# A change to a kernel

A Trainium2 kernel in raw Bass. Each change is traced through the code before it is run; then its result is given, and at the end why.

## The inputs

From the reference program:

~~~python
D_MODEL = 1024
BATCH = 1
SEQ = 256
DEPTH = 2
GRID_W = 64
CTX_LEN = 256
N_MIXERS = 4
EPS = 1e-6
ROPE_THETA = 10000.0
Q_BLOCK = 128
FNET_GROUPS = 8
FNET_GROUP_DIM = D_MODEL // FNET_GROUPS
DIFF_HEAD_DIM = 64
DIFF_HEADS = D_MODEL // (2 * DIFF_HEAD_DIM)
HGRN_EXPAND = 128
HGRN_HEADS = D_MODEL // HGRN_EXPAND
HGRN_HEAD_V = D_MODEL // HGRN_HEADS
HGRN_FORGET_DIM = HGRN_HEADS * HGRN_EXPAND
HGRN_CHUNK = 64
GQA_HEAD_DIM = 128
GQA_Q_HEADS = D_MODEL // GQA_HEAD_DIM
GQA_KV_HEADS = 2
GQA_GROUP = GQA_Q_HEADS // GQA_KV_HEADS
D_FF = -(-8 * D_MODEL // (3 * 256)) * 256
N_FNET_LAYERS = len(range(0, DEPTH, N_MIXERS))
N_DIFF_LAYERS = len(range(1, DEPTH, N_MIXERS))
N_HGRN_LAYERS = len(range(2, DEPTH, N_MIXERS))
N_GQA_LAYERS = len(range(3, DEPTH, N_MIXERS))
DEPTH_2 = 1
D_MIX = D_MODEL
D_LRU = D_MIX // 2
LRU_HEADS = 8
LRU_HEAD_DIM = D_LRU // LRU_HEADS
CONV_WIDTH = 4
LRU_C = 8.0
D_GLA = D_MIX - D_LRU
GLA_HEADS = 4
GLA_DV = D_GLA // GLA_HEADS
TOP_K = 2
def setup_inputs(seed=0):
    out = dict(first_inputs(seed))
    for name, value in second_inputs(seed + 1).items():
        if name != "x":
            out[name + "_2"] = value
    return out
def setup_inputs(seed=0):
    import zlib
    import numpy as np
    out = dict(_drawn_inputs(seed))
    spreads = {}
    factors = {'diff_q_gain': 3.458,
     'diff_k_gain': 4.78,
     'lru_br_2': 18.485,
     'lru_bi_2': 3.961,
     'gla_ba_2': 8.0,
     'b_coarse_2': 8.0,
     'b_fine_2': 8.0,
     'diff_subln_gain': 2.671}
    for name, (base, spread) in spreads.items():
        noise = np.random.default_rng([zlib.crc32(name.encode()), seed]).standard_normal(out[name].shape)
        drawn = base * np.exp(spread * noise) if base else spread * noise
        out[name] = __import__('jax').numpy.asarray(drawn.astype(out[name].dtype))
    for name, factor in factors.items():
        out[name] = (out[name] * factor).astype(out[name].dtype)
    return out
~~~

## The kernel

This version passes the check below. Parts that the changes do not touch are left out, as marked.

~~~python
import math
from contextlib import ExitStack
import numpy as np
import concourse.bass as bass
from concourse import mybir
F32 = mybir.dt.float32
F32R = mybir.dt.float32r
I32 = mybir.dt.int32
U32 = mybir.dt.uint32
ALU = mybir.AluOpType
ACT = mybir.ActivationFunctionType
AX = mybir.AxisListType.X
P = 128
D = 1024
KC = 8
# ... lines 16 to 19 left out
NE = 32
NP = NE // 2
EPS = 1e-6
LAM_INIT = 0.8 - 0.6 * math.exp(-0.3 * 1)
BW = 2048
# ... lines 25 to 73 left out
STREAM = [("ada", 0, 0, k) for k in range(6)]
FRONT = {0: [(0, 6), (0, 7)] + [(1, k) for k in range(5)], 1: [(1, k) for k in range(5, 8)], 2: [(2, k) for k in range(5)], 3: [(2, k) for k in range(5, 8)]}
_first = BLK["fin", 0, 0]
for _m, _t in enumerate(SPLIT):
    STREAM.append(_t)
    if 1 <= _m - _first <= 24:
        STREAM.append(("ada", 1) + divmod(_m - _first - 1, 8))
    if _t[0] == "fnet":
        STREAM += [("ada", 0, s, k) for s, k in FRONT.get(_t[1], ())]
    for _after, _s, _ks in ((("din", DIN[1]), 0, range(3)), (("din", DIN[2]), 0, (3,)), (("din", DIN[3]), 0, (4,)), (("din", DIN[4]), 0, (5,)),
# ... lines 84 to 86 left out
        if _t == _after:
            STREAM += [("ada", 2, _s, k) for k in _ks]
NPRE = len(STREAM)
MOE = []
for _p in range(NP + 1):
    if _p < NP:
# ... lines 93 to 95 left out
STREAM += MOE
PLACE = {t: n for n, t in enumerate(STREAM)}
NBLK = len(STREAM)
# ... lines 99 to 105 left out
class Signal:
    def __init__(self, sem, events):
        self.sem, self.value, self.count, self.total = sem, {}, 0, len(events)
# ... lines 109 to 111 left out
    def at(self, *name):
        return self.sem, self.value[name]
    def up(self, *name):
        self.count += 1
        assert self.value[name] == self.count, name
        return self.sem, 1
    def end(self):
        return self.sem, self.total
class Chain:
    def __init__(self, sem):
        self.sem, self.count = sem, 0
    def up(self):
        self.count += 1
        return self.sem, 1
    def now(self):
        return self.sem, self.count
def program(nc, wblk, cols_d, cons_d, small_d, wa2_d, xin_d, xnat_d, dft_d, rope_d, out_d):
    ctx = ExitStack()
    with ctx:
        def sb(name, shape, dt=F32):
            return ctx.enter_context(nc.sbuf_tensor(name, shape, dt))
        def sem(name):
            return ctx.enter_context(nc.semaphore(name))
        def signal(name, events):
            return Signal(sem(name), events)
# ... lines 137 to 199 left out
        hM = sb("hTm", [P, KC, L])
# ... lines 201 to 237 left out
            o = s * 48 + chunk6 * 8 + c
            return mod[:, layer, o:o + 1]
        eps = lcol[:, 60:61]
        ident, ones = con("ident"), con("ones")
        LAT, CX = (0, L), (L, L2)
        NORM_N = (L2, L2, L2, L, L, L, L)
        NORM_SQ = (None, chunks(FHID[0]), part(att, 0, KC, L2), part(att, 2048, KC, L), narrow(FHID[1]), sq5, xg[:, 0, :, :])
        NORM_STREAMS = ((LAT, CX), (LAT, CX), (LAT, CX), (LAT,), (LAT,), (LAT,), (LAT,))
        NORM_MOD = ((0, 0), (0, 3), (1, 0), (1, 3), (2, 0), (2, 3), None)
        NORM_GAIN = (("ng", 0), ("ng", 8), ("ng", 16), ("ng", 24), ("gmix", 0), ("gffn", 0), ("gfin", 0))
        NORM_A = {}
        for r in range(6):
            for s in range(len(NORM_STREAMS[r])):
                o = 8 * len(NORM_A)
                NORM_A[r, s] = amod[:, o:o + 8]
        NORM_A[6, 0] = col("gfin", 0, 8)
# ... lines 254 to 259 stand in the diff
        s_tile = [sem(f"tile{t}_landed") for t in range(4)]
        FILL = [14, 7, 8, 9, 10, 11, 12, 13] + [(NPRE + i) % RING for i in range(RING)] + [4, 5, 6]
        slots, landings, uses = {}, {}, {}
        for n in range(NBLK):
            i = n - NPRE
            slot = n % RING if i < 0 else FILL[i % RING2]
            uses[slot] = uses.get(slot, 0) + 1
            slots[n], landings[n] = slot, uses[slot]
        def landed(tag):
            n = PLACE[tag]
            return s_ring[slots[n]], 16 * landings[n]
        def block_of(tag):
            slot = slots[PLACE[tag]]
            if slot == 14:
                return small[:, NSM - 1024:NSM + 1024]
            return ring[:, slot, :] if slot < RING else ring2[:, slot - RING, :] if slot < 13 else flat(tmp)
        s_hi = signal("weights_high", [(m, h) for m in range(len(SPLIT)) for h in range(4)])
        s_lov = signal("weights_low_dve", [(m, h) for m in range(len(SPLIT)) for h in dve_quarters(m)])
        s_log = signal("weights_low_pool", [(m, h) for m in range(len(SPLIT)) for h in pool_quarters(m)])
        def quarter(m, h):
            n = width(SPLIT[m]) // 4
            r = slice(h * n, (h + 1) * n)
            return block_of(SPLIT[m])[:, r], whi[:, m % 2, r], wlo[:, m % 2, r]
        events = []
        for m, t in enumerate(SPLIT):
            if t[0] in ("fnet", "fin"):
                mine = [[t + (0,)], [t + (1,)]]
            elif t[0] == "fout":
                kn = 4 if t[3] < 5 else 2
                mine = [[t[:3] + (4 * t[3] + kk,)] for kk in range(kn)]
                if t[3] == 5:
                    mine[-1:] = [[("fend",) + t[1:3] + (q,)] for q in range(4)]
            elif t[0] == "din" and t[1] < 4:
                mine = [[t + (0,)]]
            elif t[0] == "din":
                mine = [[t + (0,)], [t + (1,)]]
            else:
                mine = [[t]]
            mine[-1].append(("done", m))
            events += mine
        s_wmm = signal("weight_products", events)
        s_cond = signal("conditions_ready", [("c0",), ("c2",)])
        s_zero = signal("cleared", [("cact",), ("eps",), ("pick",), ("lx",), ("sT",)])
        events = []
        for n, (layer, s) in enumerate(SETS):
            mine = [[("sum", n)]] if layer == 1 else [[(n, k)] for k in range(8)]
            mine[-1].append(("rows", n))
            events += mine
        s_adam = signal("ada_products", events)
        s_adv = signal("ada_weighted", [(n, k) for n in (3, 4, 5) for k in range(8)])
        s_arow = signal("ada_rows", [(n,) for n in range(9)])
        s_adat = signal("ada_columns", [(n,) for n in range(9)])
# ... lines 312 to 319 stand in the diff
        s_ny = signal("normed", triples)
        s_nh = signal("normed_high", [t for t in triples if t[0] < 6])
        s_nl = signal("normed_low", [t for t in triples if 1 <= t[0] < 5])
        s_xsum = signal("token_squares", [(t,) for t in range(4)])
        s_xroot = signal("token_roots", [(0,)])
        s_fs = signal("token_waves_scaled", [(t,) for t in range(4)])
        s_a0 = signal("fnet_scales", [(0,)])
        s_d1 = signal("dft_tokens", [(c,) for c in range(KC)])
        s_za = signal("spectrum_scaled_act", [(c,) for c in range(0, KC, 2)])
        s_zv = signal("spectrum_scaled_dve", [(c,) for c in range(1, KC, 2)])
        s_dc = signal("spectrum_shifted", [(c,) for c in range(KC)])
        s_d2 = signal("dft_channels", [(c,) for c in range(KC)])
        s_d2q = signal("dft_sines_kept", [(c,) for c in range(KC)])
        s_d2s = signal("dft_joined", [(c,) for c in range(KC)])
        s_d2h = signal("dft_high", [(c,) for c in range(KC)])
        s_d2l = signal("dft_low", [(c,) for c in range(KC)])
# ... lines 336 to 379 left out
        s_xv = signal("mixer_dve", [("wll",), ("lam",), ("glr",), ("rate",), ("z",), ("gs",), ("cv", 0), ("cv", 1), ("gq",), ("gk",), ("gb",), ("cv", 2), ("cv", 3),
                                    ("gv", 0), ("qd",), ("kd",), ("gv", 1), ("la",), ("st", 0), ("st", 1), ("st", 2), ("u0",), ("u",)]
                      + [("sc", t2, h) for t2 in range(2) for h in range(4)] + [("scan", c) for c in range(4)] + [("ll", c) for c in range(4)]
                      + [("gdiag",), ("gm", 0), ("ml", 0), ("gm", 1), ("ml", 1)])
        s_xg = signal("mixer_pool", [("ke",), ("gx",)] + [("y", c) for c in range(4)] + [("osq", 0), ("osq", 1)])
        s_mxx = signal("mixer_added", [(c,) for c in range(KC)])
        TURN = ((0, 0), (1, 0), (0, 1), (1, 1))
        s_a5 = signal("router_gains", [("gain",), ("rows",), ("const",), ("rstd",)])
        s_cr = signal("router_constant", [("cr",)])
        s_z = signal("tokens_scaled", [(c,) for c in range(KC)])
        s_lg = signal("router_logits", [("lg",)])
        s_htr = signal("tokens_turned", TURN)
        s_hth = signal("tokens_high", TURN)
        s_htl = signal("tokens_low", TURN)
        s_gexp = signal("group_exp", [(t2,) for t2 in range(2)])
        s_texp = signal("top_exp", [(t2,) for t2 in range(2)])
# ... lines 396 to 402 stand in the diff
        r_spp = signal("r_spread", [(p,) for p in range(NP)])
        r_sc = signal("r_scattered", [(p, half) for p in range(NP) for half in range(2)])
        r_sel = signal("r_selected", [(q,) for q in range(8)])
        r_gxv = signal("r_gathered_dve", [(q, j) for q in range(8) for j in (0, 2)])
        r_gxa = signal("r_gathered_act", [(q, j) for q in range(8) for j in (1, 3)])
        r_sil = signal("r_gates", [(p,) for p in range(NP)])
        r_hid = signal("r_hidden", [(p,) for p in range(NP)])
        r_hidT = signal("r_hidden_turned", [(p,) for p in range(NP)])
        r_gw = signal("r_weights", [(p,) for p in range(NP)])
        r_sw = signal("r_weights_turned", [(p,) for p in range(NP)])
        r_gs = signal("r_slot_weights", [(p,) for p in range(NP)])
        r_oh = signal("r_out_high", [(p, half) for p in range(NP) for half in range(2)])
        r_ol = signal("r_out_low", [(p, half) for p in range(NP) for half in range(2)])
        d_dg = signal("d_diagonals", [("dg",)])
        d_bc = signal("d_factors", [("bc",)])
        d_hy = signal("d_normed", [(c,) for c in range(KC)])
# ... lines 419 to 526 left out
        def expert_block(tag):
            return block_of(tag).rearrange("p (k c) -> p k c", k=4)
# ... lines 529 to 534 left out
        def sync(e):
# ... lines 536 to 541 left out
            def room(i):
# ... lines 543 to 545 left out
                elif FILL[i] < RING:
                    used(STREAM[NPRE - RING + i - 8])
                elif i == 1:
                    e.wait_ge(*s_xp.end())
                    e.wait_ge(*s_xa.end())
                    e.wait_ge(*s_xv.end())
                    e.wait_ge(*s_xg.end())
                elif FILL[i] == 4:
                    e.wait_ge(*s_mxx.end())
                    e.wait_ge(*s_htr.end())
            for t in range(4):
                e.dma_start(xnat[:, t, :], xnat_d[:, t, :]).then_inc(s_tile[t], 16)
            for n, tag in enumerate(STREAM):
                i = n - NPRE
                if i >= RING2:
                    e.wait_ge(*s_rel.at(*STREAM[n - RING2]))
                elif i >= 0:
                    room(i)
# ... lines 564 to 586 stand in the diff
                t = e.matmul(bank[SUM_BANK[r]][:, 0:n], ones, NORM_SQ[r][:, c, 0:n], start=c == 0, stop=c == KC - 1)
            if cs[-1] == KC - 1:
                t.then_inc(*s_sum.up(r))
        def pe(e):
            def warm(n, b):
                constants_only(e, n, b)
            def ada_rows(n, ks):
                layer, s = SETS[n]
                for k in ks:
                    tag = ("ada", layer, s, k)
                    w = block_of(tag)
                    e.wait_ge(*landed(tag))
                    if k == 0 and n:
                        e.wait_ge(*s_arow.at(n - 1))
                        if n == 1:
                            e.wait_ge(*s_mod.at(0, 1))
                    for g in range(4):
# ... lines 604 to 622 left out
            def router(cs):
                for c in cs:
                    e.wait_ge(*s_sqv.at(5, c))
# ... lines 626 to 713 left out
            def ffn(layer, around, after_chunk, after_block):
                n = FN[layer]
                H, hsp = FH[layer], FHSP[layer]
                last = len(NORM_STREAMS[2 * layer + 1]) - 1
# ... lines 718 to 722 left out
                for what, k in FIRST_PAIRS:
                    if first[what] is None:
                        first[what] = parts(("fin", layer, what), KC)
                    if what == 0:
                        e.wait_ge(*s_nl.at(2 * layer + 1, k, last))
# ... lines 728 to 751 left out
                for half in range(2):
                    for kb in range(6):
                        kn = 4 if kb < 5 else 2
                        ws = parts(("fout", layer, half, kb), kn)
                        for kk in range(kn):
                            k = 4 * kb + kk
                            e.wait_ge(*s_hpl.at(layer, half, k))
                            hp = [hsp[:, k % NSP[layer], x, 0:n] for x in range(2)]
                            for q in (2, 3, 0, 1) if k == 0 and half == 0 else range(4):
# ... lines 761 to 769 left out
                                t = mm3(bank[(4 * half + q) % 6][:, 0:n], [w[:, kk, q * P:(q + 1) * P] for w in ws], hp, k == 0, k == FC - 1)
# ... lines 771 to 823 left out
            def scores(j):
# ... lines 825 to 828 left out
                elif j >= 2:
                    e.wait_ge(*s_sexp.at(j - 2))
                for c in range(2):
                    pr = slice(64 * c, 64 * c + 64)
# ... lines 833 to 953 left out
            def project(n, ms=range(2)):
# ... lines 955 to 957 left out
                if n >= 3:
# ... lines 959 to 961 left out
                    elif before in (6, 7):
# ... lines 963 to 993 left out
            def states():
# ... lines 995 to 997 left out
                for n in range(3):
                    half = slice(64 * (n % 2), 64 * (n % 2) + 64)
# ... lines 1000 to 1004 left out
            def chunk_scores():
# ... lines 1006 to 1008 left out
                for t2 in range(2):
                    for h in range(4):
                        m, hh = h // 2, h % 2
                        pr = slice(64 * hh, 64 * hh + 64)
# ... lines 1013 to 1017 left out
            def heads(m):
                for hh in range(2):
                    h = 2 * m + hh
                    pr = slice(64 * hh, 64 * hh + 64)
# ... lines 1022 to 1043 left out
            def mixer_out(b, ks):
# ... lines 1045 to 1047 left out
                elif ks[0] == 0:
# ... lines 1049 to 1131 left out
            with e.Else():
                s_sum.count -= 1
                pe_dense(e)
                pe_sums(e, 6)
        def gather(e, q, j):
            e.wait_ge(*r_sel.at(q))
            if q == 0:
                e.wait_ge(*(s_htl.at(1, 0) if j < 2 else s_htl.end()))
            elif j % 2:
                e.wait_ge(*r_hidT.at(2 * (q - 1) + j // 2))
            else:
                e.wait_ge(*r_sw.at(2 * (q - 1) + j // 2))
            for i in range(2):
                c = 4 * (j // 2) + 2 * i + j % 2
                for n in range(4):
                    t = e.matmul(gather_bank(q, j)[:, i * 256:(i + 1) * 256], h2[n % 2][:, n // 2, c * P:(c + 1) * P], Gs[:, q % 2, n // 2, :],
                                 start=n == 0, stop=n == 3)
            t.then_inc(*r_gxp.up(q, j))
        def pe_routed(e):
# ... lines 1151 to 1159 stand in the diff
                            t.then_inc(*s_rel.up(*tags[i]))
            def gate_up(p):
                q, o = p // 2, 128 * (p % 2)
                lhs = lambda k, i: xg[:, q % 2, k, o + 64 * i:o + 64 * i + 64]
                if 1 <= p < 15:
                    e.wait_ge(*r_gxa.at((p + 1) // 2, 1 if p % 2 else 3))
                else:
                    e.wait_ge(*(r_hidT.at(14) if p else r_gxa.at(0, 1)))
                if p == 0:
                    e.wait_ge(*r_gxv.at(0, 0))
                side_by_side(bank[4], p, "eg", 0, 0, lhs, True, False)
                if p % 2 == 0:
                    e.wait_ge(*r_gxv.at(q, 2))
                if p == 0:
                    e.wait_ge(*r_gxa.at(0, 3))
                side_by_side(bank[4], p, "eg", 1, 4, lhs, False, True)
                if 1 <= p < 15:
                    e.wait_ge(*r_gxv.at((p + 1) // 2, 0 if p % 2 else 2))
                elif p:
# ... lines 1179 to 1186 left out
            def spread(p):
                e.wait_ge(*r_gw.at(p))
                for t2 in range(2):
                    t = e.transpose(bank[5][:, t2 * P:(t2 + 1) * P], Gw[:, p % 2, t2, :], ident)
                t.then_inc(*r_spp.up(p))
            def down(p):
                lhs = lambda k, i: hidT[:, p % 2, k, 64 * i:64 * i + 64]
                e.wait_ge(*r_hidT.at(p))
                for half in range(2):
                    if p:
                        e.wait_ge(*r_ol.at(p - 1, half))
                    side_by_side(bank[6 + half], p, "ed", half, 0, lhs, True, True)
            def scatter(p, half):
                e.wait_ge(*r_sw.at(p))
                for part_ in range(2):
                    e.wait_ge(*(r_ol if part_ else r_oh).at(p, half))
                    for c in range(4 * half, 4 * half + 4):
# ... lines 1204 to 1211 stand in the diff
                    gate_up(p)
                if p >= 2:
                    for half in range(2):
                        scatter(p - 2, half)
                if p < NP:
                    turn_h(p)
                    spread(p)
                if 1 <= p <= NP:
                    down(p - 1)
# ... lines 1221 to 1230 stand in the diff
            e.matmul(bank[7][:, 0:L], ones, rst[:, 0, 0:L], start=True, stop=True).then_inc(*d_bc.up("bc"))
            e.wait_ge(*d_hm.end())
            for t2 in range(2):
                e.transpose(bank[4][0:NE, t2 * P:(t2 + 1) * P], comb[:, t2, :], ident).then_inc(*d_ct.up(t2))
            def all_tokens(p, name):
                for kh in range(2):
                    for i in range(2):
                        tag = (name, 2 * p + i, kh)
                        w = expert_block(tag)
                        e.wait_ge(*landed(tag))
                        for kk in range(4):
                            for f in range(4):
                                if kh == 0 and kk == 0:
                                    x = 2 * p + i
                                    if name == "eg":
                                        e.wait_ge(*d_wbc.at(2 * p + 1))
                                        if p:
# ... lines 1248 to 1250 left out
                                t = e.matmul(bank[4 + 2 * i + f // 2][:, (f % 2) * L:(f % 2 + 1) * L], w[:, kk, f * P:(f + 1) * P],
                                             hM[:, 4 * kh + kk, 0:L], start=kh == 0 and kk == 0 and f % 2 == 0, stop=kh == 1 and kk == 3,
                                             skip_group_check=True)
                        t.then_inc(*s_rel.up(*tag))
            def up(p):
                for i in range(2):
                    x = 2 * p + i
                    e.wait_ge(*d_selv.at(x))
                    e.wait_ge(*d_cta.at("comb"))
                    if p:
                        e.wait_ge(*d_hid.at(2 * p - 2, 3))
                    e.matmul(bank[4 + i][:, 0:L], selb[0:NE, :], combT[0:NE, :], start=True, stop=True).then_inc(*d_selp.up(x))
                all_tokens(p, "eg")
                all_tokens(p, "eu")
            def down(p):
                for half in range(2):
                    for i in range(2):
# ... lines 1268 to 1274 stand in the diff
                                    e.wait_ge(*d_hw.at(x, k))
                                t = e.matmul(acc(4 * half + q), w[:, k, q * P:(q + 1) * P], hide[:, p % 2, i, k, :],
                                             start=p == 0 and i == 0 and q % 2 == 0 and k == 0, stop=p == NP - 1 and i == 1 and k == 3,
                                             skip_group_check=True)
                        t.then_inc(*s_rel.up(*tag))
            for p in range(NP + 1):
                if p < NP:
# ... lines 1282 to 1288 stand in the diff
                while at[0] < min(upto, 4 * len(SPLIT)):
                    m, h = divmod(at[0], 4)
                    at[0] += 1
                    w, hi, _ = quarter(m, h)
                    if h == 0:
                        e.wait_ge(*landed(SPLIT[m]))
                        if m >= 2:
                            e.wait_ge(*s_wmm.at("done", m - 2))
                    e.activation(hi, w, ACT.Copy).then_inc(*s_hi.up(m, h))
            def arow_of(i):
                e.wait_ge(*s_adam.at("rows", i))
                if i:
                    e.wait_ge(*s_adat.at(i - 1))
                e.activation(arow[:, :], bank[7][:, :], ACT.Copy).then_inc(*s_arow.up(i))
            def square(r, c, ready):
                n = NORM_N[r]
                ready(c)
                e.activation(NORM_SQ[r][:, c, 0:n], xT[:, c, 0:n], ACT.Square).then_inc(*s_sqa.up(r, c))
            def squares(r, ready, cs):
                for c in cs:
                    square(r, c, ready)
# ... lines 1310 to 1313 left out
            def high(r):
                layer, chunk6 = NORM_MOD[r]
                dst = NORM_DST[r] if r == 5 else NORM_DST[r][0]
                for c in range(KC):
                    for s, (a, b) in enumerate(NORM_STREAMS[r]):
                        if c == 0:
                            e.wait_ge(*modulated(layer, s, chunk6))
                        e.wait_ge(*s_ny.at(r, c, s))
# ... lines 1322 to 1333 left out
            e.wait_ge(*s_xsum.end())
# ... lines 1335 to 1360 left out
            for c in range(KC):
# ... lines 1362 to 1371 left out
                if c >= 4:
                    for a in {4: (0,), 5: (2,), 6: (), 7: (4, 6)}[c]:
                        square(1, a, lambda a: e.wait_ge(*s_fnx.at(a, 1)))
            def ffn(layer, ready, after_norm, after_fin, after_block):
# ... lines 1376 to 1378 left out
                def high_pair(half, k):
# ... lines 1380 to 1383 left out
                    elif half and before < FC - 1:
                        e.wait_ge(*s_wmm.at("fout", layer, 0, before))
                    elif half:
                        e.wait_ge(*s_wmm.at("fend", layer, 0, 3))
                    e.activation(hsp[:, k % nsp, 0, 0:n], hid[:, k, 0:n], ACT.Copy).then_inc(*s_hph.up(layer, half, k))
                if layer:
                    squares(3, ready, (6,))
# ... lines 1391 to 1407 left out
                for half in range(2):
                    pairs_done = 0 if half else nsp
                    for kb in range(6):
                        kn = 4 if kb < 5 else 2
                        m = BLK["fout", layer, half, kb]
                        for kk in range(kn):
                            while pairs_done < min(FC, 4 * kb + kk + nsp):
                                high_pair(half, pairs_done)
                                pairs_done += 1
                            split(4 * (m + 1) + (kk + 1) * (4 // kn))
                        after_block(6 * half + kb)
            def early2(j):
# ... lines 1420 to 1422 left out
                if j in (8, 9):
                    a = 2 * (j - 8)
                    e.wait_ge(*s_hpl.at(0, 1, a))
                    square(2, a, lambda c: e.wait_ge(*s_fx.at(0, c, 1)))
# ... lines 1427 to 1430 left out
            squares(2, lambda c: e.wait_ge(*s_fx.at(0, c, 1)), (4, 6))
# ... lines 1432 to 1507 left out
            for b in range(4):
                split(4 * (BLK["dout", b] + 2))
                if b:
                    square(3, 2 * b - 2, lambda c: e.wait_ge(*s_ax.at(c)))
            def early4(j):
                if j in (8, 9):
# ... lines 1514 to 1516 left out
                    square(4, a, lambda c: e.wait_ge(*s_fx.at(1, c, 0)))
            ffn(1, lambda c: e.wait_ge(*s_ax.at(c)), lambda: None, lambda p: arow_of(7) if p == 8 else None, early4)
            def project(n):
# ... lines 1520 to 1522 left out
                if b in (0, 1, 2, 3, 8, 9):
# ... lines 1524 to 1527 left out
                    elif b < 4:
# ... lines 1529 to 1533 left out
            squares(4, lambda c: e.wait_ge(*s_fx.at(1, c, 0)), (4, 6))
# ... lines 1535 to 1600 left out
            e.activation(rstd, bank[5][:, 128:144].rearrange("p (t x) -> p x t", x=8)[:, 0, :], ACT.Sqrt, bias=eps, scale=1.0 / D).then_inc(*s_root.up(5))
            e.wait_ge(*s_a5.at("rstd"))
            for t2, q in TURN:
                e.wait_ge(*s_htr.at(t2, q))
                src, r = bank[TURN_BANK[t2, q]][:, :], slice(q * 512, (q + 1) * 512)
                e.activation(h2[0][:, t2, r], src, ACT.Copy, scale=rstd[:, t2:t2 + 1]).then_inc(*s_hth.up(t2, q))
            for t2 in range(2):
                o = 128 * t2
                e.wait_ge(*s_rv.at("m1", t2))
                e.activation(tiny[:, o + 48:o + 52], tiny[:, o:o + 4], ACT.Exp, bias=tiny[:, o + 38:o + 39],
                             accum_out=tiny[:, o + 52:o + 53]).then_inc(*s_gexp.up(t2))
            for t2 in range(2):
                o = 128 * t2
                e.wait_ge(*s_rv.at("d", t2))
                e.activation(tiny[:, o + 93:o + 94], tiny[:, o + 92:o + 93], ACT.Exp).then_inc(*s_texp.up(t2))
            act_gathered(e, 0, 1)
            act_gathered(e, 0, 3)
# ... lines 1618 to 1630 stand in the diff
        def act_gathered(e, q, j):
            e.wait_ge(*r_gxp.at(q, j))
            for i, dst, src, shift in gathered_chunks(q, j):
                t = e.activation(dst, src, ACT.Identity, bias=shift)
            t.then_inc(*r_gxa.up(q, j))
        def act_routed(e):
            for p in range(NP + 1):
                q = p // 2
                if p < NP:
                    e.wait_ge(*s_rel.at("eg", 2 * p + 1, 1))
                    if p:
                        e.wait_ge(*r_hid.at(p - 1))
                    e.activation(sgb, bank[4][:, :], ACT.Silu).then_inc(*r_sil.up(p))
                    e.wait_ge(*r_trp.at(p))
                    if p >= 2:
                        e.wait_ge(*s_rel.at("ed", 2 * p - 3, 1))
                    e.activation(hidT[:, p % 2, :, :], bank[4][:, :].rearrange("p (k n) -> p k n", k=4), ACT.Copy).then_inc(*r_hidT.up(p))
                if 1 <= p <= NP:
                    e.wait_ge(*r_gs.at(p - 1))
                    for half in range(2):
                        e.wait_ge(*s_rel.at("ed", 2 * p - 1, half))
                        if p >= 2:
                            e.wait_ge(*r_sc.at(p - 2, half))
# ... lines 1654 to 1657 left out
        def act_dense(e):
            for c in range(KC):
                e.wait_ge(*d_hy.at(c))
                e.activation(hM[:, c, :], hM[:, c, :], ACT.Identity, bias=modcol(2, 0, 3, c)).then_inc(*d_hm.up(c))
            e.wait_ge(*d_ct.at(1))
            e.activation(combT[0:NE, :], bank[4][0:NE, 0:L], ACT.Copy).then_inc(*d_cta.up("comb"))
            for p in range(NP):
# ... lines 1665 to 1670 left out
                for i in range(2):
                    x = 2 * p + i
                    e.wait_ge(*s_rel.at("eg", 2 * p + 1, 1))
# ... lines 1674 to 1677 left out
        def pool(e):
# ... lines 1679 to 1686 left out
            def split(upto):
                while at[0] < min(upto, len(SPLIT)):
                    m = at[0]
                    at[0] += 1
                    for h in pool_quarters(m):
                        w, hi, lo = quarter(m, h)
# ... lines 1693 to 1736 left out
            e.wait_ge(*s_ny.at(4, KC - 1, 0))
# ... lines 1738 to 1761 left out
        own_v = Chain(sem("dve_own"))
# ... lines 1763 to 1779 left out
        def dve(e):
            at = [0]
            def split(upto):
                while at[0] < min(upto, 4 * len(SPLIT)):
                    m, h = divmod(at[0], 4)
                    at[0] += 1
                    if h in dve_quarters(m):
                        w, hi, lo = quarter(m, h)
# ... lines 1788 to 1797 left out
            def weigh(p, s):
                n, k = 3 + p // 8, p % 8
                tag = ("ada", 1, p // 8, k)
                w, c = block_of(tag), cact[:, 0, k, s:s + 1]
                if s == 0:
                    e.wait_ge(*landed(tag))
                    if k:
                        e.wait_ge(*s_adv.at(n, k - 1))
                    elif n > 3:
# ... lines 1807 to 1813 left out
            def square(r, c, ready):
                n = NORM_N[r]
                ready(c)
                e.tensor_tensor(NORM_SQ[r][:, c, 0:n], xT[:, c, 0:n], xT[:, c, 0:n], ALU.mult).then_inc(*s_sqv.up(r, c))
            def squares(r, ready, cs):
                for c in cs:
                    square(r, c, ready)
# ... lines 1821 to 1831 left out
            def normed(r):
# ... lines 1833 to 1844 left out
                for c in range(KC):
                    for s, (a, b) in enumerate(NORM_STREAMS[r]):
                        y = (hM if r == 6 else NORM_SQ[r])[:, c, a:b]
                        e.scalar_tensor_tensor(y, xT[:, c, a:b], NORM_A[r, s][:, c:c + 1], rst[:, 0, a:b], ALU.mult, ALU.mult).then_inc(*s_ny.up(r, c, s))
# ... lines 1849 to 1902 left out
            for c in range(KC):
# ... lines 1904 to 1906 left out
                for s in range(2):
                    r = slice(s * L, (s + 1) * L)
                    e.scalar_tensor_tensor(xT[:, c, r], tmp[:, c % 4, r], modcol(0, s, 2, c), xT[:, c, r], ALU.mult, ALU.add).then_inc(*s_fnx.up(c, s))
                if c % 2:
                    square(1, c, lambda c: e.wait_ge(*s_fnx.at(c, 1)))
            mods(2)
            def ffn(layer, ready, after_fin, after_k):
# ... lines 1914 to 1936 left out
                for half in range(2):
                    pairs_done = 2 if half else nsp
                    for kb in range(6):
                        kn = 4 if kb < 5 else 2
                        m = BLK["fout", layer, half, kb]
                        for kk in range(kn):
                            while pairs_done < min(FC, 4 * kb + kk + nsp):
                                low_pair(half, pairs_done)
                                pairs_done += 1
                            split(4 * (m + 1) + (kk + 1) * (4 // kn))
                            after_k(6 * half + kb, kk)
                        if kb == 5:
                            for q in range(4):
# ... lines 1950 to 1953 left out
                                for s in range(ns):
                                    r = slice(s * L, (s + 1) * L)
# ... lines 1956 to 1961 left out
            def ada_fout(j, kk):
                if j < 2 and kk % 2:
                    weigh(22 + j, kk // 2)
                if (j, kk) == (5, 0):
                    mods(5)
                if j in (8, 9) and kk == 3:
                    square(2, 2 * j - 15, lambda c: e.wait_ge(*s_fx.at(0, c, 1)))
# ... lines 1969 to 1971 left out
            squares(2, lambda c: e.wait_ge(*s_fx.at(0, c, 1)), (5, 7))
# ... lines 1973 to 2034 left out
            def sum_values(i):
                r = slice(8 * i, 8 * i + 8)
# ... lines 2037 to 2040 left out
            def scale_values(i):
                r = slice(8 * i, 8 * i + 8)
# ... lines 2043 to 2081 left out
            for b in range(4):
# ... lines 2083 to 2086 left out
                square(3, 2 * b + 1, lambda c: e.wait_ge(*s_ax.at(c)))
            def early4(j, kk):
                if j in (8, 9) and kk == 3:
                    square(4, 2 * j - 15, lambda c: e.wait_ge(*s_fx.at(1, c, 0)))
            ffn(1, None, lambda p, m: mods(7) if (p, m) == (10, 1) else None, early4)
            def project(n):
# ... lines 2093 to 2095 left out
                if b in (4, 5, 6, 7):
# ... lines 2097 to 2100 left out
                    elif b == 5:
# ... lines 2102 to 2116 left out
            squares(4, lambda c: e.wait_ge(*s_fx.at(1, c, 0)), (5, 7))
# ... lines 2118 to 2152 left out
            for m in range(8):
                o = slice(m * 64, (m + 1) * 64)
# ... lines 2155 to 2172 left out
            for n in range(3):
# ... lines 2174 to 2176 left out
                for m in range(2):
                    for hh in range(2):
                        pr = slice(64 * hh, 64 * hh + 64)
# ... lines 2180 to 2223 left out
            def low_heads(pr):
                o2 = slice(4 + 2 * pr, 6 + 2 * pr)
# ... lines 2226 to 2242 left out
            for b in range(4):
# ... lines 2244 to 2249 left out
                for m in range(2):
                    square(5, 2 * b + m, lambda c: e.wait_ge(*s_mxx.at(c)))
# ... lines 2252 to 2258 left out
            def tokens_low(q):
                for t2 in range(2):
                    r = slice(q * 512, (q + 1) * 512)
# ... lines 2262 to 2297 left out
            e.wait_ge(*s_htr.end())
# ... lines 2299 to 2308 left out
            tokens_low(1)
            e.tensor_scalar(lcol[:, 62:63], lcol[:, 61:62], float(SLOTS), None, ALU.is_gt).then_inc(*own_v.up())
            e.wait_ge(*own_v.now())
            e.tensor_copy(flag[:, :], lcol[:, 62:63]).then_inc(*s_rv.up("flag"))
            dve_gathered(e, 0, 0)
            dve_gathered(e, 0, 2)
            e.wait_ge(*s_texp.at(1))
            e.wait_ge(*s_gexp.at(1))
            own(e.tensor_scalar(cols_of(94), cols_of(93), 1.0, None, ALU.add))
            own(e.tensor_tensor(cols_of(94), cols_of(94), cols_of(52), ALU.mult))
            for t in range(2):
                own(e.reciprocal(col_of(t, 95), col_of(t, 94)))
            own(e.tensor_tensor(cols_of(96), cols_of(95), cols_of(93), ALU.mult))
            own(e.tensor_tensor(cols_of(100, 8), cols_of(74, 8), wide(95, 8), ALU.mult))
            own(e.tensor_tensor(cols_of(116, 8), cols_of(84, 8), wide(96, 8), ALU.mult))
            own(e.tensor_tensor(cols_of(100, 8), cols_of(100, 8), cols_of(116, 8), ALU.add))
# ... lines 2325 to 2347 stand in the diff
            for t2 in range(2):
                for i in range(4):
                    t = e.tensor_scalar(Gs[:, q % 2, t2, 64 * i:64 * i + 64], slot_row, rkm[:, t2, 4 * q + i:4 * q + i + 1], None, ALU.is_equal)
            t.then_inc(*r_sel.up(q))
        def dve_gathered(e, q, j):
            e.wait_ge(*r_gxp.at(q, j))
            for i, dst, src, shift in gathered_chunks(q, j):
                t = e.tensor_scalar(dst, src, shift, None, ALU.add)
            t.then_inc(*r_gxv.up(q, j))
        def dve_routed(e):
            def slot_weights(p):
                if p >= 2:
                    e.wait_ge(*r_spp.at(p - 2))
                for t2 in range(2):
                    for i in range(2):
                        x = 2 * p + i
# ... lines 2364 to 2367 left out
            for p in range(NP + 1):
                q = p // 2
                if p < NP:
# ... lines 2371 to 2373 left out
                    e.wait_ge(*s_rel.at("eu", 2 * p + 1, 1))
# ... lines 2375 to 2378 left out
                    if p >= 2:
                        e.wait_ge(*r_sc.at(p - 2, 1))
# ... lines 2381 to 2383 left out
                if p >= 1:
                    e.wait_ge(*r_gs.at(p - 1))
                    for half in range(2):
                        r = slice(half * 512, (half + 1) * 512)
                        e.wait_ge(*r_oh.at(p - 1, half))
                        if p >= 2:
                            e.wait_ge(*r_sc.at(p - 2, half))
# ... lines 2391 to 2394 left out
                if p + 1 < NP:
                    slot_weights(p + 1)
        def dve_dense(e):
# ... lines 2398 to 2401 left out
            for c in range(KC):
                e.scalar_tensor_tensor(hM[:, c, :], xT[:, c, 0:L], A5[:, c:c + 1], bank[7][:, 0:L], ALU.mult, ALU.mult).then_inc(*d_hy.up(c))
            def select(x):
                e.tensor_copy(selb[0:NE, :], ident[0:NE, x:x + 1].to_broadcast([NE, P])).then_inc(*d_selv.up(x))
            for p in range(NP):
# ... lines 2407 to 2411 left out
                for i in range(2):
                    x = 2 * p + i
                    e.wait_ge(*s_rel.at("eu", 2 * p + 1, 1))
                    if p >= 2:
                        e.wait_ge(*s_rel.at("ed", 2 * p - 3, 1))
# ... lines 2417 to 2467 left out
def kernel(**inputs):
# ... lines 2469 to 2472 left out
    shapes = {"wblk": (NBLK, P, BW), "cols": (P, NCOL), "cons": (P, NCON), "small": (P, NSM), "wa2": (16, 256),
# ... lines 2474 to 2476 left out
    program(nc, ap["wblk"], ap["cols"], ap["cons"], ap["small"], ap["wa2"], ap["xin"], ap["xnat"], ap["dft"], ap["rope"], out)
# ... lines 2478 to 2482 left out
    wblk = np.zeros((NBLK, P, BW), np.float32)
    for n, t in enumerate(STREAM):
        if t[0] == "ada":
            m = w["w_ada_2"][0] if t[1] == 2 else w["w_ada"][t[1]]
            wblk[n] = m[t[3] * P:(t[3] + 1) * P, t[2] * BW:(t[2] + 1) * BW]
        elif t[0] == "fin":
            b = t[2] // 2 + (t[2] % 2) * (DFF // 256)
            wblk[n] = colblock(w["ffn_w_in"][t[1]], b)
        elif t[0] == "fout":
            kn = 4 if t[3] < 5 else 2
            wblk[n, :, :kn * 512] = rowblock(w["ffn_w_out"][t[1]], t[3], kn, t[2])
        elif t[0] == "eg":
            wblk[n] = rowblock(w["w_gate_2"][0, t[1]], t[2], 4, 0)
        elif t[0] == "eu":
            wblk[n] = rowblock(w["w_up_2"][0, t[1]], t[2], 4, 0)
        elif t[0] == "ed":
            wblk[n] = rowblock(w["w_down_2"][0, t[1]], 0, 4, t[2])
        else:
            name = {"fnet": "fnet_w_out", "din": "diff_w_in", "dout": "diff_w_out", "win": "w_in_2", "wout": "w_out_2"}[t[0]]
            wblk[n] = colblock(w[name][0], t[1])
# ... lines 2503 to 2540 left out
    for name, src in (("wr", "lru_wr_2"), ("wi", "lru_wi_2")):
        a = np.zeros((P, 4, P), np.float32)
        for h in range(8):
            r = slice(64 * (h % 2), 64 * (h % 2) + 64)
# ... lines 2545 to 2550 left out
    arrays = {"in_wblk": wblk, "in_cols": cols, "in_cons": cons, "in_dft": dft, "in_rope": rope, "in_small": small,
# ... lines 2552 to 2555 left out
~~~

## The check

Each version is built for the chip and then run in the instruction-level simulator with its race detector on. The run must end, and the outputs must be finite and agree with the reference within bounds. A version can fail by a data race, a semaphore race, a deadlock, NaN or inf, wrong values, a read of memory that it has not written, or a refusal by the build. The simulator fills memory that was never written with NaN and refuses most reads of bytes that still belong to an earlier tile.

## Change 1, to the kernel above

~~~diff
--- before.py
+++ after.py
@@ -254,6 +254,7 @@
         NORM_DST = (None, FH[0], AH, FH[1], XH, hM, hM)
         SUM_BANK = (None, 5, 3, 5, 3, 5, 4)
         s_ring = [sem(f"ring{i}_landed") for i in range(RING2)]
+        s_last = [sem(f"last_blocks{kk}_landed") for kk in range(4)]
         s_cols, s_cons, s_x = sem("cols_landed"), sem("cons_landed"), sem("x_landed")
         s_dft, s_small, s_wa2, s_out = sem("dft_landed"), sem("small_landed"), sem("wa2_landed"), sem("out_stored")
         s_rope_in = sem("rope_landed")
@@ -312,8 +313,8 @@
         s_mod = signal("modulation", [(n, s) for n in range(9) for s in range(1 if n >= 6 else 2)])
         def modulated(layer, s, chunk6):
             return s_mod.at(3 * layer + chunk6 // 2, s)
-        s_sqa = signal("squares_act", [(r, c) for r in range(1, 5) for c in range(0, KC, 2)] + [(6, c) for c in range(KC)])
-        s_sqv = signal("squares_dve", [(r, c) for r in range(1, 5) for c in range(1, KC, 2)] + [(5, c) for c in range(KC)])
+        s_sqa = signal("squares_act", [(r, c) for r in range(1, 5) for c in range(0, KC, 2)] + [(6, c) for c in range(KC - 1)])
+        s_sqv = signal("squares_dve", [(r, c) for r in range(1, 5) for c in range(1, KC, 2)] + [(5, c) for c in range(KC)] + [(6, KC - 1)])
         s_sum = signal("sums", [(r,) for r in range(1, 7)])
         s_root = signal("roots", [(r,) for r in range(1, 7)])
         triples = [(r, c, s) for r in (1, 2, 3, 4, 6) for c in range(KC) for s in range(len(NORM_STREAMS[r]))]
@@ -396,7 +397,7 @@
         s_rv = signal("routing_dve", [[(name, 0), (name, 1)] for name in ("m1", "asg", "d")] + [("rkm",), ("flag",), [("comb", 0), ("comb", 1)]])
         s_rank = signal("ranks", [("rank",)])
         s_rel = signal("experts_used", MOE)
-        s_done = signal("experts_done", [(0,), (1,)])
+        s_done = signal("experts_done", [("all",)])
         s_fin = signal("final_added", [(c,) for c in range(KC)])
         r_gxp = signal("r_gathered", [(q, j) for q in range(8) for j in (1, 0, 3, 2)])
         r_trp = signal("r_turned", [(p,) for p in range(NP)])
@@ -564,23 +565,28 @@
                 elif n >= RING:
                     used(STREAM[n - RING])
                 w = width(tag)
-                e.dma_start(block_of(tag)[:, 0:w], wblk[n, :, 0:w]).then_inc(landed(tag)[0], 16)
+                if n < NBLK - 2:
+                    e.dma_start(block_of(tag)[:, 0:w], wblk[n, :, 0:w]).then_inc(landed(tag)[0], 16)
                 if n == 17:
                     e.dma_start(xT[:, :, :], xin_d).then_inc(s_x, 16)
                 if n == 30:
                     e.dma_start(small[:, 0:NSM], small_d).then_inc(s_small, 16)
                     e.dma_start(wa2[:, :], wa2_d).then_inc(s_wa2, 16)
-            for c in (0, 4):
-                e.wait_ge(*s_ny.at(6, c + 3, 0))
-                e.dma_start(out_d[:, c:c + 4, :], hM[:, c:c + 4, :]).then_inc(s_out, 16)
-            e.wait_ge(s_out, 32)
+            for kk in range(4):
+                r = slice(512 * kk, 512 * kk + 512)
+                for n in (NBLK - 2, NBLK - 1):
+                    e.dma_start(block_of(STREAM[n])[:, r], wblk[n, :, r]).then_inc(s_last[kk], 16)
+            for c, n in ((0, 4), (4, 2), (6, 2)):
+                e.wait_ge(*s_ny.at(6, c + n - 1, 0))
+                e.dma_start(out_d[:, c:c + n, :], hM[:, c:c + n, :]).then_inc(s_out, 16)
+            e.wait_ge(s_out, 48)
         def constants_only(e, n, b):
             for _ in range(n):
                 e.matmul(bank[b][:, :], ones, cons[:, 0:512], start=True, stop=True)
         def pe_sums(e, r, cs=range(KC)):
             n = NORM_N[r]
             for c in cs:
-                if c % 2 and r < 6:
+                if (c % 2 if r < 6 else c == KC - 1):
                     e.wait_ge(*s_sqv.at(r, c))
                 else:
                     e.wait_ge(*s_sqa.at(r, c))
@@ -1151,9 +1157,13 @@
             def side_by_side(out, p, name, half, kcs, lhs, start, stop):
                 tags = [(name, 2 * p + i, half) for i in range(2)]
                 ws = [expert_block(tag) for tag in tags]
-                e.wait_ge(*landed(tags[0]))
-                e.wait_ge(*landed(tags[1]))
+                last = PLACE[tags[1]] == NBLK - 1
+                if not last:
+                    e.wait_ge(*landed(tags[0]))
+                    e.wait_ge(*landed(tags[1]))
                 for kk in range(4):
+                    if last:
+                        e.wait_ge(s_last[kk], 32)
                     for i in range(2):
                         t = e.matmul(out[64 * i:64 * i + 64, :], lhs(kcs + kk, i), ws[i][:, kk, :], start=start and kk == 0, stop=stop and kk == 3)
                         if kk == 3:
@@ -1204,8 +1214,6 @@
                         t = e.matmul(acc(c), osp[:, part_, c * P:(c + 1) * P], Sw[:, p % 2, :], start=p == 0 and part_ == 0 and c % 2 == 0,
                                      stop=p == NP - 1 and part_ == 1, skip_group_check=True)
                 t.then_inc(*r_sc.up(p, half))
-                if p == NP - 1:
-                    e.wait_ge(*r_sc.at(p, half)).then_inc(*s_done.up(half))
             for p in range(NP + 2):
                 q = p // 2
                 if p < NP:
@@ -1221,10 +1229,9 @@
                 if q < 7:
                     gather(e, q + 1, 2 * (p % 2) + 1)
                     gather(e, q + 1, 2 * (p % 2))
-            constants_only(e, 3, 5)
             pe_sums(e, 6)
         def pe_dense(e):
-            s_rel.count = s_done.count = 0
+            s_rel.count = 0
             e.wait_ge(*r_gxa.at(0, 3))
             e.wait_ge(*r_gxv.at(0, 2))
             e.wait_ge(*d_dg.at("dg"))
@@ -1268,7 +1275,10 @@
                         x = 2 * p + i
                         tag = ("ed", x, half)
                         w = expert_block(tag)
-                        e.wait_ge(*landed(tag))
+                        if PLACE[tag] < NBLK - 2:
+                            e.wait_ge(*landed(tag))
+                        for kk in range(4 if PLACE[tag] >= NBLK - 2 else 0):
+                            e.wait_ge(s_last[kk], 32)
                         for q in range(4):
                             for k in range(4):
                                 if q == 0 and half == 0:
@@ -1282,7 +1292,7 @@
                     up(p)
                 if p >= 1:
                     down(p - 1)
-            e.wait_ge(*s_rel.end()).then_inc(s_done.sem, 2)
+            e.wait_ge(*s_rel.end()).then_inc(*s_done.up("all"))
         def act(e):
             at = [0]
             def split(upto):
@@ -1618,13 +1628,13 @@
             e.wait_ge(*s_rv.at("flag"))
             over = e.value_load(flag[0:1, 0:1], min_val=0, max_val=1)
             def last_norm():
-                squares(6, lambda c: e.wait_ge(*s_fin.at(c)), range(KC))
+                squares(6, lambda c: e.wait_ge(*s_fin.at(c)), range(KC - 1))
                 root(6)
             with e.If(over == 0):
                 act_routed(e)
                 last_norm()
             with e.Else():
-                s_sqa.count -= KC
+                s_sqa.count -= KC - 1
                 s_root.count -= 1
                 act_dense(e)
                 last_norm()
@@ -2325,23 +2335,25 @@
             e.tensor_tensor(grouped(comb), in_group(100), by_group(44), ALU.mult).then_inc(*s_rv.up("comb", 0))
             e.wait_ge(*s_rv.at("comb", 1))
             over = e.value_load(flag[0:1, 0:1], min_val=0, max_val=1)
-            def last_norm():
+            def last_norm(ready):
                 for c in range(KC):
                     if c % 4 == 0:
-                        e.wait_ge(*s_done.at(c // 4))
+                        ready(c // 4)
                     added_last(c)
+                square(6, KC - 1, lambda c: e.wait_ge(*s_fin.at(c)))
                 normed(6)
             def added_last(c):
                 e.scalar_tensor_tensor(xT[:, c, 0:L], acc(c), modcol(2, 0, 5, c), xT[:, c, 0:L], ALU.mult, ALU.add).then_inc(*s_fin.up(c))
             with e.If(over == 0):
                 dve_routed(e)
-                last_norm()
+                last_norm(lambda half: e.wait_ge(*r_sc.at(NP - 1, half)))
             with e.Else():
                 s_fin.count -= KC
                 s_ny.count -= KC
+                s_sqv.count -= 1
                 own_v.count -= 1
                 dve_dense(e)
-                last_norm()
+                last_norm(lambda half: e.wait_ge(*s_done.at("all")))
         def dve_select(e, q):
             if q >= 2:
                 e.wait_ge(*r_gxp.at(q - 2, 2))
~~~

### Trace

1. The hunks in order:
- `s_last`: four new semaphores.
- `s_sqa` loses (6,7) and `s_sqv` gains (6,7) as its last event.
- `s_done` shrinks to the one event ("all",).
- Sync: blocks NBLK-2 and NBLK-1 are no longer loaded inside the loop. After it come eight DMAs of 512 columns each on `s_last[kk]`. The output goes as 4+2+2 chunks with a final wait for 48.
- `pe_sums`: for r=6, chunk 7 waits on `s_sqv`.
- `side_by_side`: per-kk waits for the last pair.
- `scatter`: the forwarding wait into `s_done` is gone.
- `constants_only(e, 3, 5)` is gone; it wrote bank 5.
- `pe_dense`: count reset, `s_last` waits in `down`, one `s_done` increment.
- ACT: seven squares instead of eight, with the matching rollback.
- DVE: `last_norm(ready)`, square of chunk 7 into `xg[:, 0, 7, :]`, rollback of `s_sqv`.

2. Which tags are the last two? The MOE construction lines are left out, but `Signal.up` asserts order against `s_rel`. The dense `down(15)` ups ("ed",30,0), ("ed",31,0), ("ed",30,1), ("ed",31,1), and this is the last release of that path. So NBLK-2 is ("ed",30,1) and NBLK-1 is ("ed",31,1). In `side_by_side` the call p=15, half=1 has `tags[1]` = ("ed",31,1), so `last` is true only there, and both members of the pair are exactly the deferred blocks. Call p=15, half=0 has `tags[1]` at NBLK-3 and keeps its ring waits.

3. Are the slices the ones each matmul reads? `expert_block` is `"p (k c) -> p k c", k=4` over 2048 columns, so k=kk is columns 512kk..512kk+511, equal to `r`. kk=0 gives 0..511, kk=2 gives 1024..1535, kk=3 gives 1536..2047. `ws[i][:, kk, :]` for i=0,1 is read after `wait_ge(s_last[kk], 32)`. Two DMAs each add 16, and 32 is the full count of both, so the warning in the Trainium skill's page on DMA about two transfers sharing one semaphore (an early partial count satisfying a wait) does not bite: no smaller value is awaited. All four slices together cover the whole block.

4. Do the deferred writes still wait for the slot's old tenant? The loop still runs `e.wait_ge(*s_rel.at(*STREAM[n - RING2]))` for both n before any of the eight DMAs. The slot is `FILL[i % RING2]`, so the previous tenant is exactly n-RING2. Could the delay of NBLK-2 behind the wait for NBLK-1 close a cycle? That wait needs the release of STREAM[NBLK-1-RING2], consumed on PE before anything reads NBLK-2. No cycle. The ring semaphores of those two slots end 16 short, but only `landed(tag)` reads them, and both printed consumers of these tags now bypass it.

5. Dense `down`: PLACE >= NBLK-2 holds for ("ed",30,1) and ("ed",31,1). Each waits all four `s_last` at 32 before q=0, k=0. The others, such as ("ed",30,0), keep `landed`. The If and Else branches both find the values at 32, since sync issues the loads unconditionally.

6. `s_done` removed from the routed path: who orders DVE's read of `acc(c)`? `ready(c // 4)` at c=0 waits `r_sc.at(15, 0)` = 31, and at c=4 `r_sc.at(15, 1)` = 32. The increment is on the last matmul of the half (part_=1, c=3 or 7). The Trainium skill's page on TensorE says matmuls complete in program order, so parts 0 and 1 for c=0..3 have landed at 31. While DVE reads chunks 0..3, PE writes chunks 4..7. The definition of `acc` is left out; `start` on `c % 2 == 0` with L=256 fits two chunks per 2 KiB bank, so halves share no bank. The old forwarder opened the same window: it fired after half 0, with half 1 following.

7. Can `r_sc` be met by other increments? Only `scatter` ups it, only in the routed branch, and only DVE's routed lambda waits for 31 and 32. In the dense branch, `s_done.up("all")` takes count 0 to 1 and matches value 1. Nothing in the routed trace raises the count, so dropping the reset of `s_done.count` is harmless. The increment sits on a wait for `s_rel.end()`, and `s_rel` is raised by the matmuls themselves, so it marks completion rather than dispatch.

8. Square bookkeeping. `s_sqv` has 16 events for r=1..4, 8 for r=5, then (6,7) = 25. Routed DVE ups to 25; the Else does `s_sqv.count -= 1` back to 24, then ups 25 again. `s_sqa` for r=6 has seven events, ACT runs `range(KC - 1)`, and the rollback is 7. At run time one branch executes, so each semaphore gets one set. `pe_sums(6)`: c=0..6 wait on `s_sqa`, c=7 evaluates `c == KC - 1` and waits on `s_sqv` at 25. For r<6 the condition is still `c % 2`.

9. Is the DVE square itself ordered? It reads `xT[:, 7, 0:256]`, just written by `added_last(7)` on the same engine. The Trainium skill's Vector page warns that DRAIN does not make a same-engine read-after-write safe; the `ready` lambda waits `s_fin.at(7)`, the completion of that write, which closes it. Both inputs are the same SBUF slice, so the start quadrants are equal.

10. Its destination `xg[:, 0, 7, :]` is a new DVE write where ACT wrote before. Chunk 7 comes from 4*(3//2)+2*1+1, i.e. j=3, an ACT gather. In the routed path, the last fill of half 0 is q=6. `gate_up(12)` ((p+1)//2 = 6, even) waits `r_gxa.at(6, 3)`, so PE is after ACT's write. PE's reads of half 0 at p=12 and 13 precede scatter(15), so `r_sc` at 32 covers the write and the reads. In the dense path ACT wrote q=0, j=3; `pe_dense` begins with `e.wait_ge(*r_gxa.at(0, 3))` and later raises `s_done`, which DVE awaited. Ordered in both. ACT's own squares touch c=0..6 only, disjoint columns.

11. Deadlock around the norm? DVE issues the square before `normed(6)`. ACT needs s_fin up to chunk 6, then `root(6)`; PE needs seven from ACT and one from DVE; `normed` follows the root. No cycle appears. The lines heading `normed` and `root` are left out.

12. Removal of the three warm matmuls: they wrote bank 5, while `SUM_BANK[6]` is 4, so nothing visible consumes their result. `pe_sums` writes bank 4 only after `s_sqa.at(6, 0)`, which follows `act_routed` on ACT and, through `s_fin`, `dve_routed` on DVE. Readers of bank 4 are finished.

13. Output: waits at chunks 3, 5, 7 of `s_ny`; the DMAs cover 0..3, 4..5, 6..7, each after its last chunk. Three times 16 is 48. Each `normed` chunk is increment-guarded on one engine, and DVE instructions are FIFO.

14. Semaphore budget: four more against the 256 on the core, of which some are reserved. The printed names and the omitted stretch suggest well under 200, but the exact total cannot be formed. SBUF and PSUM do not grow.

15. Weighing: no fault was found. The riskiest new access is DVE's write of `xg[:, 0, 7, :]`, closed by `e.wait_ge(*r_sc.at(NP - 1, half))` in the routed path and `s_done.at("all")` in the dense one. Next is the per-slice load, closed by `e.wait_ge(s_last[kk], 32)`. What remains is in unseen lines: hidden uses of `landed` or the semaphore total. The forecast is a pass.

Verdict before the run: it passes the check (chance of passing: 90 in 100).

### Result

The version passed the check. It also gave the right result on a Trainium2 chip.

## Why change 1 passed

A near version failed with a semaphore race:

~~~text
SemaphoreRace: PE (I-15426) waits for semaphore $100 ring0_landed >= 912, which can be met by SP (I-881) (incremented it to 912) and also by SP (I-887) (incremented it to 960): on hardware the wait may pass after either.
~~~

From that version to this one:

~~~diff
--- before.py
+++ after.py
@@ -255,4 +255,5 @@
         SUM_BANK = (None, 5, 3, 5, 3, 5, 4)
         s_ring = [sem(f"ring{i}_landed") for i in range(RING2)]
+        s_last = [sem(f"last_blocks{kk}_landed") for kk in range(4)]
         s_cols, s_cons, s_x = sem("cols_landed"), sem("cons_landed"), sem("x_landed")
         s_dft, s_small, s_wa2, s_out = sem("dft_landed"), sem("small_landed"), sem("wa2_landed"), sem("out_stored")
@@ -266,7 +267,7 @@
             uses[slot] = uses.get(slot, 0) + 1
             slots[n], landings[n] = slot, uses[slot]
-        def landed(tag, quarter=3):
+        def landed(tag):
             n = PLACE[tag]
-            return s_ring[slots[n]], 16 * (landings[n] + (quarter if n >= NBLK - 2 else 0))
+            return s_ring[slots[n]], 16 * landings[n]
         def block_of(tag):
             slot = slots[PLACE[tag]]
@@ -567,9 +568,4 @@
                 if n < NBLK - 2:
                     e.dma_start(block_of(tag)[:, 0:w], wblk[n, :, 0:w]).then_inc(landed(tag)[0], 16)
-                elif n == NBLK - 1:
-                    for kk in range(4):
-                        r = slice(512 * kk, 512 * kk + 512)
-                        for m in (n - 1, n):
-                            e.dma_start(block_of(STREAM[m])[:, r], wblk[m, :, r]).then_inc(landed(tag)[0] if m == n else landed(STREAM[m])[0], 16)
                 if n == 17:
                     e.dma_start(xT[:, :, :], xin_d).then_inc(s_x, 16)
@@ -577,4 +573,8 @@
                     e.dma_start(small[:, 0:NSM], small_d).then_inc(s_small, 16)
                     e.dma_start(wa2[:, :], wa2_d).then_inc(s_wa2, 16)
+            for kk in range(4):
+                r = slice(512 * kk, 512 * kk + 512)
+                for n in (NBLK - 2, NBLK - 1):
+                    e.dma_start(block_of(STREAM[n])[:, r], wblk[n, :, r]).then_inc(s_last[kk], 16)
             for c, n in ((0, 4), (4, 2), (6, 2)):
                 e.wait_ge(*s_ny.at(6, c + n - 1, 0))
@@ -1158,8 +1158,11 @@
                 tags = [(name, 2 * p + i, half) for i in range(2)]
                 ws = [expert_block(tag) for tag in tags]
+                last = PLACE[tags[1]] == NBLK - 1
+                if not last:
+                    e.wait_ge(*landed(tags[0]))
+                    e.wait_ge(*landed(tags[1]))
                 for kk in range(4):
-                    if kk == 0 or PLACE[tags[1]] == NBLK - 1:
-                        e.wait_ge(*landed(tags[0], kk))
-                        e.wait_ge(*landed(tags[1], kk))
+                    if last:
+                        e.wait_ge(s_last[kk], 32)
                     for i in range(2):
                         t = e.matmul(out[64 * i:64 * i + 64, :], lhs(kcs + kk, i), ws[i][:, kk, :], start=start and kk == 0, stop=stop and kk == 3)
@@ -1273,5 +1276,8 @@
                         tag = ("ed", x, half)
                         w = expert_block(tag)
-                        e.wait_ge(*landed(tag))
+                        if PLACE[tag] < NBLK - 2:
+                            e.wait_ge(*landed(tag))
+                        for kk in range(4 if PLACE[tag] >= NBLK - 2 else 0):
+                            e.wait_ge(s_last[kk], 32)
                         for q in range(4):
                             for k in range(4):
~~~

The easiest place to break is the waiting on the two final blocks, each brought in by four DMAs issued back to back. The near version let the four quarters of one block share that block's ring semaphore: `landed(tag, kk)` asked for `landings + kk` times 16. The message shows the outcome. PE waited for `ring0_landed >= 912`, which I-881 brings to 912, while I-887 brings the same semaphore to 960. The gap of 48 is three further quarters, all in flight, so increments of a later quarter could fill the count before the first quarter had landed.

The Trainium skill's page on DMA gives the rule: a transfer's 16 increments arrive engine by engine, and two transfers in flight on one semaphore can satisfy a partial threshold. The message enforces it.

This version still puts two DMAs on each semaphore, `s_last[kk]`, but PE asks only for `e.wait_ge(s_last[kk], 32)`. Two times 16 is 32, every increment that semaphore ever receives, so no subset can meet it. Dense `down` waits all four at 32. The slots' old tenants stay protected by `e.wait_ge(*s_rel.at(*STREAM[n - RING2]))`, run for both blocks before the eight DMAs. The version passed the check and gave the right result on the chip; which branch those runs took is not shown.

The trace in hindsight. The forecast was right. Step 3 decided it: it named the shared-semaphore hazard and closed it with 32 as the full count of both DMAs, the very point the near version's message turns on. Recounts agree: `r_sc` 31 and 32, `s_sqv` 25 with 24 after rollback, output 48. Step 2 inferred the last two tags from the release order because the MOE lines are left out. Step 6 relied on the unseen `acc`, step 11 on unseen heads of `normed` and `root`. Step 14's "well under 200" semaphores was a guess; the pass settles only that the build accepts the total.

To carry over. When one load is split into several DMAs so that compute can start early, check that every increment on that semaphore which an awaited value does not count is ordered after the wait or after the increments it counts; without that order, a step in the middle of a shared count proves no particular piece has landed.
